# A change to a kernel

A Trainium2 kernel in Tile for eight cores. Each change is traced through the code before it is run; then its result is given, and at the end why.

## The inputs

From the reference program:

~~~python
D_MODEL = 2048
BATCH = 1
SEQ = 256
DEPTH = 2
N_META = 16
MIX_WIDTH = D_MODEL
V_DIM = 128
QK_NOPE = 128
QK_ROPE = 64
QK_DIM = QK_NOPE + QK_ROPE
ATT_HEADS = (MIX_WIDTH // 2) // V_DIM
ATT_WIDTH = ATT_HEADS * V_DIM
Q_LORA = 512
KV_LORA = 256
HY_WIDTH = MIX_WIDTH - ATT_WIDTH
HY_ORDER = 2
SHORT_CONV = 3
FILT_EMB = 33
FILT_BANDS = (FILT_EMB - 1) // 2
FILT_ORDER = 64
DECAY_TARGET = 1e-2
FAST_DECAY_PCT = 0.3
SLOW_DECAY_PCT = 1.5
D_FF = -(-8 * D_MODEL // (3 * 256)) * 256
ROPE_THETA = 10000.0
Q_BLOCK = 128
EPS = 1e-6
IN_COLS = Q_LORA + KV_LORA + QK_ROPE + (HY_ORDER + 1) * HY_WIDTH
kernel_name = 'hybrid_mla_hyena_encoder'
_drawn_inputs = setup_float32
def setup_float32(seed: int = 0) -> dict:
    key = jax.random.key(0)
    ks = jax.random.split(key, 32)
    def nrm(k, shape, scale):
        return jax.random.normal(k, shape, jnp.float32) * scale
    return {
        'x': nrm(ks[0], (BATCH, SEQ, D_MODEL), 1.0),
        'meta_tokens': nrm(ks[1], (N_META, D_MODEL), 1.0),
        'norm_mix_g': 1.0 + nrm(ks[2], (DEPTH, D_MODEL), 0.02),
        'w_in': nrm(ks[3], (DEPTH, D_MODEL, IN_COLS), D_MODEL ** -0.5),
        'q_lat_g': 1.0 + nrm(ks[4], (DEPTH, Q_LORA), 0.02),
        'kv_lat_g': 1.0 + nrm(ks[5], (DEPTH, KV_LORA), 0.02),
        'w_uq': nrm(ks[6], (DEPTH, Q_LORA, ATT_HEADS * QK_DIM), Q_LORA ** -0.5),
        'w_ukv': nrm(ks[7], (DEPTH, KV_LORA, ATT_HEADS * (QK_NOPE + V_DIM)), KV_LORA ** -0.5),
        'q_norm_g': 1.0 + nrm(ks[8], (DEPTH, QK_DIM), 0.02),
        'k_norm_g': 1.0 + nrm(ks[9], (DEPTH, QK_DIM), 0.02),
        'conv_w': nrm(ks[10], (DEPTH, SHORT_CONV, (HY_ORDER + 1) * HY_WIDTH), SHORT_CONV ** -0.5),
        'conv_b': nrm(ks[11], (DEPTH, (HY_ORDER + 1) * HY_WIDTH), 0.02),
        'filt_w1': nrm(ks[12], (DEPTH, FILT_EMB, FILT_ORDER), FILT_EMB ** -0.5),
        'filt_b1': nrm(ks[13], (DEPTH, FILT_ORDER), 0.1),
        'filt_freq1': 1.0 + nrm(ks[14], (DEPTH, FILT_ORDER), 0.1),
        'filt_w2': nrm(ks[15], (DEPTH, FILT_ORDER, FILT_ORDER), FILT_ORDER ** -0.5),
        'filt_b2': nrm(ks[16], (DEPTH, FILT_ORDER), 0.1),
        'filt_freq2': 1.0 + nrm(ks[17], (DEPTH, FILT_ORDER), 0.1),
        'filt_w3': nrm(ks[18], (DEPTH, FILT_ORDER, 2 * HY_WIDTH), FILT_ORDER ** -0.5),
        'hy_skip': nrm(ks[19], (DEPTH, HY_WIDTH), 1.0),
        'attn_out_g': 1.0 + nrm(ks[20], (DEPTH, ATT_WIDTH), 0.02),
        'hy_out_g': 1.0 + nrm(ks[21], (DEPTH, HY_WIDTH), 0.02),
        'w_out': nrm(ks[22], (DEPTH, MIX_WIDTH, D_MODEL), MIX_WIDTH ** -0.5),
        'norm_ffn_g': 1.0 + nrm(ks[23], (DEPTH, D_MODEL), 0.02),
        'w_gate': nrm(ks[24], (DEPTH, D_MODEL, D_FF), D_MODEL ** -0.5),
        'w_up': nrm(ks[25], (DEPTH, D_MODEL, D_FF), D_MODEL ** -0.5),
        'w_down': nrm(ks[26], (DEPTH, D_FF, D_MODEL), D_FF ** -0.5),
    }
def setup_float32(seed=0):
    import zlib
    import numpy as np
    out = dict(_drawn_inputs(seed))
    spreads = {}
    factors = {'q_lat_g': 4.885,
     'q_norm_g': 5.168,
     'k_norm_g': 4.579,
     'attn_out_g': 3.438,
     'hy_out_g': 3.797,
     'norm_ffn_g': 3.564}
    for name, (base, spread) in spreads.items():
        noise = np.random.default_rng([zlib.crc32(name.encode()), seed]).standard_normal(out[name].shape)
        drawn = base * np.exp(spread * noise) if base else spread * noise
        out[name] = __import__('jax').numpy.asarray(drawn.astype(out[name].dtype))
    for name, factor in factors.items():
        out[name] = (out[name] * factor).astype(out[name].dtype)
    return out
def setup_inputs():
    return {k: jnp.asarray(v).astype(jnp.bfloat16) for k, v in setup_float32(0).items()}
~~~

## The kernel

This version passes the check below. Parts that the changes do not touch are left out, as marked.

~~~python
import contextlib
import math
import ml_dtypes
import numpy as np
import concourse.bass as bass
from concourse import mybir
BF = mybir.dt.bfloat16
F32 = mybir.dt.float32
HF = mybir.dt.float16
ALU = mybir.AluOpType
AF = mybir.ActivationFunctionType
NC = 8
T = 272
NM = 16
D = 2048
KT = 16
DFF = 5632
FC = DFF // NC
EPS = 1e-6
NFR = 273
TB = [(0, 16), (16, 128), (144, 128)]
ALLMESH = ("core_a", "core_b", "hbm")
# ... lines 23 to 36 left out
def _bf(a):
    return np.ascontiguousarray(a).astype(ml_dtypes.bfloat16)
def _h(a):
    return np.ascontiguousarray(a).astype(np.float16)
def _f(a):
    return np.ascontiguousarray(a).astype(np.float32)
def _tables():
# ... lines 44 to 69 left out
    dec = np.exp(-tt[:, None] * dl[None, :])
    decay = np.zeros((NC, 128, 3, 128))
    for c in range(NC):
        for b, (o, m) in enumerate(TB):
            decay[c, :m, b] = dec[o : o + m, c * 128 : (c + 1) * 128]
    oneh = np.zeros((NC, 8, 1))
    for c in range(NC):
# ... lines 77 to 83 left out
    P = np.zeros((64, 128))
    for m in range(128):
        src = m if m < 64 else ((m - 64) + 32) % 64
        P[src, m] = 1.0
    Dd = np.zeros((128, 128))
    for i in range(128):
        for j in range(128):
            if i % 64 == j % 64:
                Dd[i, j] = 1.0
    return dict(fwd=_h(fwd), inv=_h(inv), rope=_f(rope), zT=_h(z.T), decay=_h(decay), oneh=_bf(oneh), mt=_f(mt),
                sel=_f(sel), P=_bf(P), Dd=_bf(Dd), ident=_bf(np.eye(128)), identh=_h(np.eye(128)), identf=_f(np.eye(128)))
def kernel(tc, ins, outs):
    nc = tc.nc
    out = outs[0]
    V, S, PE, SY, G = nc.vector, nc.scalar, nc.tensor, nc.sync, nc.gpsimd
    tab = _tables()
    dr = {k: nc.inline_tensor(v, name="tb_" + k) for k, v in tab.items()}
    ET = mybir.EngineType
    SYNC = mybir.DependencyInfo(mybir.DependencyClass.Sync, mybir.DependencyReason.DATA)
    SC = math.sqrt(192.0)
    TWO_PI = 2 * math.pi
    MAGIC = 1.5 * 2.0**23
# ... lines 106 to 113 left out
    ):
        early = contextlib.ExitStack()
        ep = early.enter_context(tc.sbuf_pool(name="early", bufs=1))
        late.enter_context(tc.manual_schedule(engines={ET.PE, ET.Activation, ET.DVE, ET.SP}))
        pid = nc.sync.partition_id()
        gpid = nc.gpsimd.partition_id()
        def psum(shape, dt=F32):
            full = pp.tile([128, 2048 // (4 if dt == F32 else 2)], dt, tag="ps", name="ps")
            return full[0 : shape[0], 0 : shape[1]]
        pace = []
        st = {"depth": 4}
        wsrc = ep.tile([128, 512], BF, name="wsrc")
        V.memset(wsrc[:], 0.0)
        st["warm"] = wsrc[:]
        wdst = pwp.tile([128, 512], F32, name="wdst")
        def warm(n, c=512):
            for _ in range(n):
                PE.matmul(wdst[:, 0:c], lhsT=st["warm"][:, 0:128], rhs=st["warm"][:, 0:c], start=True, stop=True)
        def wdma(dst, src, depth=None):
            depth = depth or st["depth"]
            i = SY.dma_start(out=dst, in_=src)
            if "gate" in st:
                tc.add_manual_dep(i.ins, st.pop("gate").ins.name, SYNC, reason="gate")
            if len(pace) >= depth:
                tc.add_manual_dep(i.ins, pace[-depth].ins.name, SYNC, reason="pace")
            pace.append(i)
            return i
        def const(name, shape, dt, src=None, eng=None, pool=None):
            t_ = (pool or cp).tile(shape, dt, name="c_" + name)
            (eng or SY).dma_start(out=t_[:], in_=src if src is not None else dr[name][:])
            return t_
        S.preload_act_table_set("natural_log_exp_and_others")
        prE = ep.tile([16, 128], BF, name="prE")
        SY.dma_start(out=prE[:], in_=ins["norm_mix_g"][0].rearrange("(k p) -> k p", p=128))
        xb = []
        xm = ep.tile([NM, D], BF, name="xm")
        for b in range(2):
            xt = ep.tile([128, D], BF, name=f"x{b}")
# ... lines 152 to 157 left out
        xm2 = ep.tile([128, 256], BF, name="xm2")
        SY.dma_start(out=xm2[:], in_=ins["meta_tokens"][:, :].rearrange("t (q c) -> (t q) c", q=8))
        mt = const("mt", [128, 16], F32, eng=G, pool=ep)
        ident = const("ident", [128, 128], BF, eng=G)
        identf = const("identf", [128, 128], F32, eng=G)
        prF = ep.tile([4, 128], BF, name="prF")
        for i, nm in enumerate(("filt_b1", "filt_freq1", "filt_b2", "filt_freq2")):
            G.dma_start(out=prF[i : i + 1, :], in_=ins[nm][:, :].rearrange("l k -> (l k)").unsqueeze(0))
        zT = const("zT", [33, T], HF, eng=G, pool=ep)
        fw1 = ep.tile([33, 2, 64], BF, name="fw1")
        G.dma_start(out=fw1[:], in_=ins["filt_w1"][:, :, :].rearrange("l k c -> k l c"))
        fw2 = ep.tile([128, 2, 64], BF, name="fw2")
# ... lines 170 to 173 left out
        def load_wl(l):
            wl = wp.tile([128, KT, 128], BF, tag="wl", name="wl")
            wi = w_in[l].rearrange("(k p) c -> p k c", p=128)
            for q in range(4):
                wdma(wl[:, q * 4 : q * 4 + 4], wi[:, q * 4 : q * 4 + 4, bass.ds(pid * 128, 128)])
            return wl
        def load_wh(l, j):
            wh = wp.tile([128, KT, 128], BF, tag=f"wh{j}", name="wh")
            wi = w_in[l].rearrange("(k p) c -> p k c", p=128)
            for q in range(4):
                wdma(wh[:, q * 4 : q * 4 + 4], wi[:, q * 4 : q * 4 + 4, bass.ds(pid * 128 + (832 + j * 1024), 128)])
            return wh
        def load_qkv(l):
            wq = wp.tile([128, 4, 256], BF, tag="wq", name="wq")
            src = ins["w_uq"][l].rearrange("(k p) c -> p k c", p=128)
            wdma(wq[:, :, 0:192], src)
            wdma(wq[:, :, 192:224], src[:, :, 160:192])
            wdma(wq[:, :, 224:256], src[:, :, 128:160])
            wkv = wp.tile([128, 2, 256], BF, tag="wkv", name="wkv")
            wdma(wkv[:], ins["w_ukv"][l].rearrange("(k p) c -> p k c", p=128))
            return wq, wkv
        def load_wo(l):
            wo = wp.tile([128, KT, 256], BF, tag="wo", name="wo")
            src = ins["w_out"][l].rearrange("(k p) c -> p k c", p=128)
            for q in (1, 0):
                for e in range(2):
                    sl = slice(q * 8 + e * 4, q * 8 + e * 4 + 4)
                    wdma(wo[:, sl], src[:, sl])
            return wo
        dpool = []
        def load_gu(l, lo, hi, ts):
            for c in range(lo, hi):
                pool = wp if c < 4 else dpool[0]
                t_ = pool.tile([128, 2, 2 * FC], BF, tag=f"gu{c}", name="gu", bufs=1)
                g_, u_ = (ins[nm][l, c * 256 : (c + 1) * 256, :].rearrange("(k p) c -> p k c", p=128) for nm in ("w_gate", "w_up"))
                wdma(t_[:, :, 0:FC], g_)
                wdma(t_[:, :, FC + 64 : 2 * FC], u_[:, :, 0:640])
                wdma(t_[:, :, FC : FC + 64], u_[:, :, 640:704])
                ts.append(t_)
        def load_down(l):
            ts = []
            wd = ins["w_down"][l].rearrange("(r q) c -> q r c", q=FC)
            for i in range(6):
                n = 128 if i < 5 else 64
                t_ = dpool[0].tile([n, NC, 256], BF, tag=f"wd{i}", name="wd", bufs=1)
                for e in range(2 if i < 5 else 1):
                    sl = slice(e * 4, e * 4 + 4) if i < 5 else slice(0, 8)
                    wdma(t_[:, sl], wd[i * 128 : i * 128 + n, sl])
                ts.append(t_)
            return ts
        prow = cp.tile([42, 128], BF, name="prow")
        V.memset(prow[:], 0.0)
        lgr = ep.tile([8, 2, 128], BF, name="lgr")
        V.memset(lgr[:], 1.0)
        own = bass.ds(pid * 128, 128)
        SY.dma_start(out=lgr[0:4], in_=ins["q_lat_g"][:, :].rearrange("l (k p) -> k l p", p=128))
        SY.dma_start(out=lgr[4:6], in_=ins["kv_lat_g"][:, :].rearrange("l (k p) -> k l p", p=128))
        oneh = const("oneh", [8, 1], BF, dr["oneh"][bass.ds(pid, 1), :, :].rearrange("o p f -> (o p) f"), pool=ep)
        Pm = const("P", [64, 128], BF)
        apid = nc.scalar.partition_id()
        aown = bass.ds(apid * 128, 128)
        S.dma_start(out=prow[0:18, :], in_=ins["conv_w"][:, :, :].rearrange("l k (j c) -> (l k j) c", j=3)[:, aown])
        S.dma_start(out=prow[18:24, :], in_=ins["conv_b"][:, :].rearrange("l (j c) -> (l j) c", j=3)[:, aown])
        S.dma_start(out=prow[24:26, :], in_=ins["attn_out_g"][:, :])
        S.dma_start(out=prow[26:28, :], in_=ins["hy_out_g"][:, :])
        S.dma_start(out=prow[28:32, :], in_=ins["norm_ffn_g"][:, :].rearrange("l (j p) -> (l j) p", p=128))
        S.dma_start(out=prow[32:34, :], in_=ins["norm_mix_g"][1, bass.ds(apid * 256, 256)].rearrange("(j p) -> j p", p=128))
        for i, nm in enumerate(("q_norm_g", "k_norm_g")):
            S.dma_start(out=prow[34 + 2 * i : 36 + 2 * i, :], in_=ins[nm][:, 0:128])
            S.dma_start(out=prow[38 + 2 * i : 40 + 2 * i, 0:64], in_=ins[nm][:, 128:192])
        WL = {0: load_wl(0)}
        WH = {0: {2: load_wh(0, 2)}}
        fw3 = kp.tile([128, 2, 128], BF, name="fw3")
        SY.dma_start(out=fw3[:], in_=ins["filt_w3"][:, :, :].rearrange("l k (j c) -> (l k) j c", j=2)[:, :, own])
        hsk = cp.tile([1, 2, 128], BF, name="hsk")
        SY.dma_start(out=hsk[:], in_=ins["hy_skip"][:, :].unsqueeze(0))
        WH[0][1] = load_wh(0, 1)
        decay = const("decay", [128, 3, 128], HF, dr["decay"][bass.ds(pid, 1)].rearrange("o p a b -> (o p) a b"), pool=kp)
        sel = const("sel", [8, 2, 128], F32)
        QKV = {0: load_qkv(0)}
        identh = const("identh", [128, 128], HF)
        fwd = cp.tile([128, 3, 2 * NFR], HF, name="c_fwd")
        SY.dma_start(out=fwd[0:16, 0, :], in_=dr["fwd"][0:16, 0, :])
        SY.dma_start(out=fwd[:, 1:3, :], in_=dr["fwd"][:, 1:3, :])
        Dm = const("Dd", [128, 128], BF)
        rope = const("rope", [128, T], F32)
        WH[0][0] = load_wh(0, 0)
        inv = const("inv", [91, 9, T], HF)
        xo = [ep.tile([n, 256], BF, name=f"xo{b}") for b, (o, n) in enumerate(TB)]
        SY.dma_start(out=xo[0][:], in_=ins["meta_tokens"][:, bass.ds(pid * 256, 256)])
        for b in range(2):
            SY.dma_start(out=xo[1 + b][:], in_=ins["x"][0, b * 128 : (b + 1) * 128, bass.ds(pid * 256, 256)])
        WO = {0: load_wo(0)}
        GU = {0: [], 1: []}
        WD = {}
        load_gu(0, 0, 4, GU[0])
        ones = cp.tile([128, 128], BF, name="ones")
        V.memset(ones[:], 1.0)
        onesf = cp.tile([128, 128], F32, name="onesf")
        V.memset(onesf[:], 1.0 / D)
        epst = {}
        for i, e in enumerate((EPS, 192.0 * EPS, 192.0 * EPS * EPS)):
            epst[e] = cp.tile([128, 1], F32, name=f"eps{i}")
            V.memset(epst[e][:], e)
        ones8 = {}
        for d in (2048, 1024):
            ones8[d] = cp.tile([8, 128], F32, name=f"ones8_{d}")
            V.memset(ones8[d][:], 1.0 / d)
        hg = bp.tile([128, NC, 2, T], HF, name="hg")
        hrow, lrow = (bp.tile([8, T], F32, name=n) for n in ("hrow", "lrow"))
        ayrow = bp.tile([8, 2 * T], F32, name="ayrow")
        acts = [bp.tile([128 if i < 5 else 64, NC, T], HF, name=f"act{i}") for i in range(6)]
        lat, mixA, mixY = acts[0:3]
        bufs = [hg, hrow, lrow, ayrow, *acts]
        h = bp.tile([128, 2, T], F32, name="h")
        hgk = lambda k: hg[:, k // 2, k % 2, :]
        with tc.collective(replica_groups=[list(range(8))], shared_outs=[b[:] for b in bufs], sems=56) as cc:
            sems = list(cc.sems)
            def gather(dst, src, pat="R p f -> S p R f"):
                s = sems.pop(0)
                inc = cc.remote_dma_broadcast_einops(dst, src, remote_sem=s, repeat=pat)
                cc.wait_inc(s, inc, acquire=[dst])
            def gather_row(dst, ps_row, o, n):
                r = kp.tile([1, T], F32, tag="row", name="row", bufs=2)
                S.copy(r[:, 0:n], ps_row)
                gather(dst[:, o : o + n], r[:, 0:n], "R p f -> S (R p) f")
            def rstd_from(ps, name, n=T, eps=EPS):
                r = kp.tile([128, T], F32, tag="rs" + name, name="rs")
                S.activation(r[:, 0:n], ps, AF.Ln, bias=epst[eps][:])
                st["last"] = S.activation(r[:, 0:n], r[:, 0:n], AF.Exp, scale=-0.5)
                return r[:, 0:n]
            def rows_rstd(rows, d, name, o=0, n=T):
                ps = psum([128, n])
                PE.matmul(ps, lhsT=ones8[d][:], rhs=rows[:, o : o + n], start=True, stop=True)
                return rstd_from(ps, name, n)
# ... lines 309 to 311 left out
            pfE = cp.tile([128, 16], F32, name="pfE")
# ... lines 313 to 316 left out
            for b in (1, 2, 0):
                src = xb[b] if b else xm2
                junk = ep.tile([128, D], BF, tag="junk", name="junk")
                ss[b] = ep.tile([128, 1], F32, name=f"ss{b}")
                S.activation(junk[:, 0 : src.shape[1]], src[:], AF.Square, accum_out=ss[b][:])
            for k in range(KT):
                pt = psum([128, T], BF)
                for b in (1, 0, 2):
                    o, n = TB[b]
                    if b == 2:
                        warm(4 if k == 0 else 1, 512 if k == 0 else 160)
                    PE.transpose(pt[:, o : o + n], xb[b][0:n, k * 128 : (k + 1) * 128], ident[0:n, 0:n])
                if k in (10, 12, 14):
                    S.mul(hgk(k), pt, pfE[:, k : k + 1])
                else:
                    V.tensor_scalar(hgk(k), pt, pfE[:, k : k + 1], None, ALU.mult)
                if k == 11:
                    for b, (o, n) in enumerate(TB):
                        dg = ep.tile([128, 128], F32, tag="dg", name="dg", bufs=3)
                        V.tensor_scalar(dg[:, 0:n], identf[:] if b else mt[:], ss[b][:], None, ALU.mult)
                        dgs.append(dg)
            for b, (o, n) in enumerate(TB):
                PE.matmul(psS0[:, o : o + n], lhsT=onesf[:], rhs=dgs[b][:, 0:n], start=True, stop=True)
            sB0 = rstd_from(psS0, "h")
            warm(1)
            pF = psum([128, 4], BF)
            PE.transpose(pF, prF[:], ident[0:4, 0:4])
            pfF = cp.tile([128, 4], F32, name="pfF")
            V.tensor_copy(pfF[:], pF)
            psz = psum([128, T])
            PE.matmul(psz, lhsT=fw1[:].rearrange("p a b -> p (a b)"), rhs=zT[:], start=True, stop=True)
            def sin_layer(ps, fr, b, last=False):
                x = ep.tile([128, T], F32, tag="sx", name="sx")
                V.tensor_scalar(x[:], ps, b, fr, ALU.add, ALU.mult)
                k = ep.tile([128, T], F32, tag="sk", name="sk")
                V.tensor_scalar(k[:], x[:], 1.0 / TWO_PI, MAGIC, ALU.mult, ALU.add)
                V.tensor_scalar(k[:], k[:], -MAGIC, None, ALU.add)
                V.scalar_tensor_tensor(x[:], k[:], -TWO_PI, x[:], ALU.mult, ALU.add)
                V.tensor_scalar(x[:], x[:], 3.1415925, -3.1415925, ALU.min, ALU.max)
                hh = kp.tile([128, T], HF, tag="sh", name="sh", bufs=1) if last else ep.tile([128, T], HF, tag="sh0", name="sh")
                S.activation(hh[:], x[:], AF.Sin)
                return hh
            h1 = sin_layer(psz, pfF[:, 1:2], pfF[:, 0:1])
            def filt2():
                ps = psum([128, T])
                PE.matmul(ps, lhsT=fw2[:].rearrange("p a b -> p (a b)"), rhs=h1[:], start=True, stop=True)
                st["h2"] = sin_layer(ps, pfF[:, 3:4], pfF[:, 2:3], True)
                S.preload_act_table_set("natural_log_exp_and_others")
                w3 = kp.tile([128, 2, 128], HF, name="w3sd")
                V.tensor_tensor(w3[:, 0, :], fw3[:, 0, :], fw3[:, 1, :], ALU.add)
                V.tensor_tensor(w3[:, 1, :], fw3[:, 0, :], fw3[:, 1, :], ALU.subtract)
                st["w3"] = w3
            def filt3(l):
                h2, w3 = st["h2"], st["w3"]
                rows = slice(l * 64, l * 64 + 64)
                if "zf" not in st:
                    st["zf"] = ep.tile([128, 3, 5, 128], HF, name="zf")
                hsd = st["zf"]
                for b, (o, n) in enumerate(TB):
                    ps = psum([128, 256])
                    PE.matmul(ps[0:n, :], lhsT=h2[rows, o : o + n], rhs=w3[rows].rearrange("p a b -> p (a b)"), start=True, stop=True)
                    for q in range(2):
                        V.tensor_tensor(hsd[0:n, b, 3 * q + l, :], ps[0:n, q * 128 : (q + 1) * 128], decay[0:n, b, :], ALU.mult)
                ps = psum([1, 128])
                PE.matmul(ps, lhsT=h2[rows, 0:1], rhs=fw3[rows, 0, :], start=True, stop=True)
                V.tensor_tensor(hsd[0:1, 0, l, :], ps, hsk[:, l, :], ALU.add)
            def dft_all(part):
                base = part * NFR
                pss = [psum([91, 384]) for _ in range(3)]
                for i in range(3):
                    for b, (o, n) in enumerate(TB):
                        PE.matmul(pss[i], lhsT=fwd[0:n, b, base + i * 91 : base + (i + 1) * 91],
                                  rhs=st["zf"][0:n, b, 2 * part : 2 * part + 3, :].rearrange("p a b -> p (a b)"), start=b == 0, stop=b == 2)
                return pss
            def dft_evac(part, pss):
                kk = cp.tile([91, 2, 384], F32, name=f"kk{part}")
                z = kp.tile([128, T], F32, tag="gt", name="gt", bufs=2)[0:91, :].bitcast(HF)[:, 0:384]
                zo, ko = (256, 0) if part == 0 else (0, 128)
                for i, ps in enumerate(pss):
                    S.copy(kk[:, :, i * 128 : (i + 1) * 128], ps[:, ko : ko + 256].rearrange("p (a b) -> p a b", a=2))
                    V.tensor_copy(z[:, i * 128 : (i + 1) * 128], ps[:, zo : zo + 128])
                st["K", part] = kk
                return z
            def params1():
                ps = psum([128, 42], BF)
                PE.transpose(ps, prow[:], ident[0:42, 0:42])
                pf = cp.tile([128, 42], F32, name="pf")
                V.tensor_copy(pf[:], ps)
                pr_ = cp.tile([64, 4], BF, name="pr_")
                V.tensor_copy(pr_[:], ps[0:64, 38:42])
                gqs = cp.tile([128, 2], F32, name="gqs")
                V.tensor_scalar(gqs[:], pf[:, 34:36], SC, None, ALU.mult)
                st.update(pf=pf, gq=gqs, pr_=pr_)
            def params2():
                pg = psum([128, 4])
                PE.matmul(pg, lhsT=Pm[:], rhs=st["pr_"][:], start=True, stop=True)
                gr = cp.tile([128, 4], F32, name="gr")
                V.tensor_scalar(gr[:, 0:2], pg[:, 0:2], SC, None, ALU.mult)
                V.tensor_copy(gr[:, 2:4], pg[:, 2:4])
                st.update(gr=gr)
            def latgain():
                ps = psum([128, 2])
                for l in range(2):
                    PE.matmul(ps[:, l : l + 1], lhsT=lgr[:, l, :], rhs=oneh[:], start=True, stop=True)
                lg = cp.tile([128, 2], F32, name="lg")
                V.tensor_copy(lg[:], ps)
                st["lg"] = lg
            def conv_diag(l):
                cd = wp.tile([128, 9, 128], BF, tag="cd", name="cd")
                for j in (2, 1, 0):
                    for t_ in range(3):
                        c = l * 9 + t_ * 3 + j
                        S.mul(cd[:, j * 3 + t_, :], ident[:], st["pf"][:, c : c + 1])
                st["cd"] = cd
            def own_residual():
                for j in range(2):
                    pt = psum([128, T], BF)
                    for b, (o, n) in enumerate(TB):
                        PE.transpose(pt[:, o : o + n], xo[b][:, j * 128 : (j + 1) * 128], ident[0:n, 0:n])
                    S.copy(h[:, j, :], pt)
            def mm(ps, lhs, rhs, n, start=True, stop=True):
                for k in range(n):
                    PE.matmul(ps, lhsT=lhs(k), rhs=rhs(k), start=start and k == 0, stop=stop and k == n - 1)
            def send_h(o, n, gcol):
                for j in range(2):
                    hs_ = kp.tile([128, T], HF, tag=f"hsnd{j}", name="hsnd", bufs=2)
                    S.mul(hs_[:, 0:n], h[:, j, o : o + n], gcol(j))
                    gather(hg[:, :, j, o : o + n], hs_[:, 0:n])
                for j in range(2):
                    q = kp.tile([128, T], BF, tag=f"hsq{j}", name="hsq")
                    S.activation(q[:, 0:n], h[:, j, o : o + n], AF.Square)
                    yield q[:, 0:n]
            def send_rows(halves):
                pr = psum([1, T])
                for qs, o, n in halves:
                    for j, q in enumerate(qs):
                        PE.matmul(pr[:, o : o + n], lhsT=ones[:, 0:1], rhs=q, start=j == 0, stop=j == 1)
                lo = min(o for _, o, _ in halves)
                gather_row(hrow, pr[:, lo:T], lo, T - lo)
            def mm_half(pairs, par):
                for ps, lhs, rhs in pairs:
                    for k in range(par, KT, 2):
                        PE.matmul(ps, lhsT=lhs(k), rhs=rhs(k), start=k == 0, stop=k == KT - 1)
            HV = [[(0, 144), (144, 128)], [(16, 128), (144, 128)]]
            def lat_row(sq):
                pr = psum([1, T])
                PE.matmul(pr, lhsT=ones[:, 0:1], rhs=sq[:], start=True, stop=True)
                gather_row(lrow, pr, 0, T)
            def layer(l):
                c0 = 16 * l
                NQ = T - c0
                QS = slice(c0, T)
                wl, wh = WL[l], WH[l]
                psL = psum([128, T])
                psV = psum([128, T])
                if l == 0:
                    latgain()
                    mm(psL, lambda k: wl[:, k, :], hgk, KT)
                else:
                    (o, n), (o2, n2) = (0, 144), (144, 128)
                    for o_, n_ in ((o, n), (o2, n2)):
# ... lines 478 to 482 left out
                        if o_ == o:
                            send_rows(st["rows"])
                            mm_half(pairs, 1)
                        else:
                            mm_half(pairs[0:1], 1)
                            sB = rows_rstd(hrow, 2048, "h")
# ... lines 489 to 491 left out
                raws = kp.tile([128, T], HF, tag="rawl", name="rawl")
                V.scalar_tensor_tensor(raws[:], psL, st["lg"][:, l : l + 1], sB, ALU.mult, ALU.mult)
                gather(lat[:], raws[:])
                raw = kp.tile([128, T], HF, tag="as", name="rawu", bufs=2)
                V.tensor_tensor(raw[:], psL, sB, ALU.mult)
                sq = kp.tile([128, T], BF, tag="sql", name="sql")
# ... lines 498 to 503 left out
                def up_of(j, ps):
                    up = kp.tile([128, T + 2], HF, tag=f"up{j}", name="up", bufs=1)
                    V.memset(up[:, 0:1], 0.0)
                    V.memset(up[:, T + 1 : T + 2], 0.0)
                    V.tensor_tensor(up[:, 1 : T + 1], ps, sB, ALU.mult)
                    return up
# ... lines 510 to 527 left out
                def x0_part(q):
                    for k in range(q * 4, q * 4 + 4):
                        PE.matmul(ps0, lhsT=wh[0][:, k, :], rhs=hgk(k), start=k == 0, stop=k == KT - 1)
# ... lines 531 to 536 left out
                def conv(j, up):
                    ps = psum([128, T])
                    mm(ps, lambda t_: cd[:, j * 3 + t_, :], lambda t_: up[:, t_ : t_ + T], 3)
                    return ps
# ... lines 541 to 544 left out
                x1c = kp.tile([128, T], F32, tag="x1c", name="x1c")
                S.activation(x1c[:], c1, AF.Identity, bias=cb(1))
                zz = kp.tile([128, T], HF, tag="zz", name="zz")
                V.scalar_tensor_tensor(zz[:], cV, cb(2), x1c[:], ALU.add, ALU.mult)
                pq1 = psum([128, NQ])
                mm(pq1, lambda k: wq[:, k, 128:256], lambda k: lat[:, k, QS], 4)
                pk = psum([128, T])
                PE.matmul(pk, lhsT=sel[:, 1, :], rhs=lrow[:], start=True, stop=True)
                sq0 = kp.tile([128, T], BF, tag="sq0", name="sq0", bufs=2)
                S.activation(sq0[:, 0:NQ], pq0, AF.Square)
                pt = psum([128, 384], HF)
                def zz_t():
                    for b, (o, n) in enumerate(TB):
                        PE.transpose(pt[0:n, b * 128 : (b + 1) * 128], zz[:, o : o + n], identh[:])
                    if l == 0:
                        zt = st["zf"][:, :, 2, :]
                    else:
                        zt = kp.tile([128, 3, 128], HF, tag="ztt", name="ztt")
                    V.tensor_copy(zt[0:16, 0, :], pt[0:16, 0:128])
                    V.tensor_copy(zt[:, 1:3, :], pt[:, 128:384].rearrange("p (a b) -> p a b", a=2))
                    return zt
                warm(1)
                if l == 0:
                    zz_t()
                skv = rstd_from(pk, "kv")
                sq1 = kp.tile([64, T], BF, tag="sq1", name="sq1", bufs=2)
                S.activation(sq1[:, 0:NQ], pq1[0:64, :], AF.Square)
                x0_part(0)
                if l:
                    ztt = zz_t()
                pss = psum([128, NQ])
                PE.matmul(pss, lhsT=sel[:, 0, :], rhs=lrow[:, QS], start=True, stop=False)
                PE.matmul(pss, lhsT=ones[:], rhs=sq0[:, 0:NQ], start=False, stop=False)
                PE.matmul(pss, lhsT=ones[0:64, :], rhs=sq1[:, 0:NQ], start=False, stop=True)
                if l:
                    x0_part(1)
                    warm(1)
                else:
                    fre = dft_all(0)
                qt = kp.tile([128, T], F32, tag="t1", name="qt")
                V.scalar_tensor_tensor(qt[:, 0:NQ], pq1, gqr, rope[:, QS], ALU.mult, ALU.mult)
                ckv = kp.tile([128, 2, T], HF, tag="ckv", name="ckv")
                for i in range(2):
                    V.tensor_tensor(ckv[:, i, :], lat[:, 4 + i, :], skv, ALU.mult)
                rq = rstd_from(pss, "q", NQ, 192.0 * EPS * EPS)
                sk1 = kp.tile([64, T], BF, tag="sq1", name="sk1", bufs=2)
                S.activation(sk1[:], lat[0:64, 6, :], AF.Square)
                pP = psum([128, T])
                PE.matmul(pP, lhsT=Pm[:], rhs=lat[0:64, 6, :], start=True, stop=True)
                tk = kp.tile([128, T], HF, tag="tk", name="tk")
                V.scalar_tensor_tensor(tk[:], pP, gkr, rope[:], ALU.mult, ALU.mult)
                prod = []
                def dft(part):
                    base = part * NFR
                    ps = psum([91, 384])
                    for i in range(3):
                        for b, (o, n) in enumerate(TB):
                            PE.matmul(ps[:, i * 128 : (i + 1) * 128], lhsT=fwd[0:n, b, base + i * 91 : base + (i + 1) * 91],
                                      rhs=ztt[0:n, b, :], start=b == 0, stop=b == 2)
                    return ps
                def dft_prod(part, z, w):
                    q, kk = (((0, 0), (3, 1)) if part == 0 else ((6, 1), (3, 0)))[w]
                    t_ = kp.tile([91, 3, 128], HF, tag=f"pr{part}{q}", name="pr")
                    V.tensor_tensor(t_[:].rearrange("p a b -> p (a b)"), z, st["K", kk][:, l, :], ALU.mult)
                    prod.append((t_, q))
                pk0 = psum([128, T])
                mm(pk0, lambda k: wkv[:, k, 0:128], lambda k: ckv[:, k, :], 2)
                sk0 = kp.tile([128, T], BF, tag="sq0", name="sk0", bufs=2)
                S.activation(sk0[:], pk0, AF.Square)
                qn0 = kp.tile([128, T], HF, tag="qn0", name="qn0")
                V.scalar_tensor_tensor(qn0[:, QS], pq0, gqn, rq, ALU.mult, ALU.mult)
                qn1 = kp.tile([128, T], HF, tag="qn1", name="qn1")
                V.tensor_tensor(qn1[:, QS], qt[:, 0:NQ], rq, ALU.mult)
                if l:
                    fre = dft(0)
                else:
                    fre = dft_evac(0, fre)
                    x0_part(1)
# ... lines 623 to 631 left out
                if l:
                    x0_part(2)
                    fim = dft(1)
                else:
                    fim = dft_all(1)
                kn0 = kp.tile([128, T], HF, tag="kn0", name="kn0")
                V.scalar_tensor_tensor(kn0[:], pk0, gkn, rk, ALU.mult, ALU.mult)
                kn1 = kp.tile([128, T], HF, tag="kn1", name="kn1")
# ... lines 640 to 644 left out
                def scores(o, n):
                    ps = psum([128, T])
                    PE.matmul(ps[0:n, :], lhsT=qn0[:, o : o + n], rhs=kn0[:], start=True, stop=False)
                    PE.matmul(ps[0:n, :], lhsT=qn1[:, o : o + n], rhs=kn1[:], start=False, stop=True)
                    mx = kp.tile([128, 1], F32, tag="mx", name="mx", bufs=3)
                    V.reduce_max(mx[0:n], ps[0:n, :], axis=mybir.AxisListType.X, negate=True)
                    pe_ = kp.tile([128, T], HF, tag="pe", name="pe", bufs=3)
                    sm = kp.tile([128, 1], F32, tag="sm", name="sm", bufs=3)
                    S.activation(pe_[0:n], ps[0:n, :], AF.Exp, bias=mx[0:n], accum_out=sm[0:n])
                    return (o, n), pe_, sm
                def diags(parts):
                    r = []
                    for (o, n), pe_, sm in parts:
                        rs = kp.tile([128, 1], F32, tag="rsm", name="rsm", bufs=3)
                        V.reciprocal(rs[0:n], sm[0:n])
                        dg = kp.tile([128, 128], HF, tag="dgp", name="dgp", bufs=3)
                        V.tensor_scalar(dg[0:n, 0:n], identh[0:n, 0:n], rs[0:n], None, ALU.mult)
                        r.append(((o, n), pe_, dg))
                    return r
                def attend1(ho, hn, parts):
                    pt = psum([128, 3 * 144])
                    for (o, n), pe_, dg in parts:
                        for kb, (ko, kn_) in enumerate(TB):
                            PE.matmul(pt[0:kn_, kb * 144 + o - ho : kb * 144 + o - ho + n], lhsT=pe_[0:n, ko : ko + kn_],
                                      rhs=dg[0:n, 0:n], start=True, stop=True)
                    PT = kp.tile([128, 3, 144], HF, tag="PT", name="PT", bufs=2)
                    S.copy(PT[0:16, 0, 0:hn], pt[0:16, 0:hn])
                    V.tensor_copy(PT[:, 1:3, 0:hn], pt[:, 144:432].rearrange("p (a b) -> p a b", a=2)[:, :, 0:hn])
                    return PT
                def attend2(ho, hn, PT):
                    po = psum([128, hn])
                    for i, kb in enumerate((1, 2, 0)):
                        kn_ = TB[kb][1]
                        PE.matmul(po, lhsT=vv[0:kn_, kb, :], rhs=PT[0:kn_, kb, 0:hn], start=i == 0, stop=i == 2)
                    as_ = kp.tile([128, T], HF, tag="as", name="as", bufs=2)
                    S.mul(as_[:, 0:hn], po, ag)
                    gather(mixA[:, :, ho : ho + hn], as_[:, 0:hn])
                    sq = kp.tile([128, T], BF, tag="sqa", name="sqa", bufs=2)
                    S.activation(sq[:, 0:hn], po, AF.Square)
                    return sq
                def attend_row(pr, sq, o, n):
                    PE.matmul(pr[:, o - c0 : o - c0 + n], lhsT=ones[:, 0:1], rhs=sq[:, 0:n], start=True, stop=True)
                (oA, nA), (oB, nB) = HV[l]
                dft_prod(1, fim, 0)
                qA = [(16, 128), (0, 16)] if l == 0 else [(16, 128)]
                rA = [scores(*q) for q in qA]
                psy = psum([128, NQ])
                def inverse(ks, first, last):
                    lst = [(prod[k], i) for k in ks for i in range(3)]
                    for c, ((t_, q), i) in enumerate(lst):
                        PE.matmul(psy, lhsT=t_[:, i, :], rhs=inv[:, q + i, QS], start=first and c == 0, stop=last and c == len(lst) - 1)
                if l == 0:
                    own_residual()
                    early.close()
                    st["warm"] = fwd[:, 1, 0:512]
                    dpool.append(late2.enter_context(tc.sbuf_pool(name="down", bufs=1, reuse_waits="tile")))
                    load_gu(0, 4, 7, GU[0])
                rB = scores(oB, nB)
                for q in range(3 if l else 2, 4):
                    x0_part(q)
                up0 = up_of(0, ps0)
                dft_prod(1, fim, 1)
                rA = diags(rA)
                vv = kp.tile([128, 3, 128], HF, tag="vv", name="vv")
# ... lines 709 to 714 left out
                x0c = kp.tile([128, T], F32, tag="x0c", name="x0c")
                S.activation(x0c[:], cX0, AF.Identity, bias=cb(0))
                inverse((0, 1, 2, 3), True, True)
                PTA = attend1(oA, nA, rA)
                yraw = kp.tile([128, T], F32, tag="x1c", name="yraw")
                V.tensor_tensor(yraw[:, 0:NQ], psy, x0c[:, QS], ALU.mult)
                ys = kp.tile([128, T], HF, tag="ys", name="ys")
# ... lines 722 to 726 left out
                warm(1)
                PTB = attend1(oB, nB, rB)
                prA = psum([1, NQ])
                attend_row(prA, sA, oA, nA)
                warm(2)
                sqy = kp.tile([128, T], BF, tag="sqy", name="sqy")
                S.activation(sqy[:, 0:NQ], yraw[:, 0:NQ], AF.Square)
                sB_ = attend2(oB, nB, PTB)
                pr = psum([1, NQ])
                PE.matmul(pr, lhsT=ones[:, 0:1], rhs=sqy[:, 0:NQ], start=True, stop=True)
                rows = kp.tile([1, 2 * T], F32, name="rows")
                S.copy(rows[:, 0:NQ], pr)
                warm(1)
                attend_row(prA, sB_, oB, nB)
                S.copy(rows[:, NQ : 2 * NQ], prA)
                gather(ayrow[:, 0 : 2 * NQ], rows[:, 0 : 2 * NQ], "R p f -> S (R p) f")
                warm(1)
                wo = WO[l]
                psYs = []
                for j in range(2):
                    ps = psum([128, NQ])
                    mm(ps, lambda r: wo[:, 8 + r, j * 128 : (j + 1) * 128], lambda r: mixY[:, r, QS], 8)
                    psYs.append(ps)
                syB = rows_rstd(ayrow, 1024, "q", 0, NQ)
                if l == 0:
                    st["gate"] = st["last"]
                    load_gu(0, 7, 8, GU[0])
                pend = []
                for hi, (o, n) in enumerate(HV[l]):
                    saB = rows_rstd(ayrow, 1024, "k", NQ + o - c0, n)
                    for j in range(2):
                        t1 = kp.tile([128, T], F32, tag="t1", name="t1")
                        V.tensor_tensor(t1[:, 0:n], psYs[j][:, o - c0 : o - c0 + n], syB[:, o - c0 : o - c0 + n], ALU.mult)
                        V.tensor_tensor(h[:, j, o : o + n], h[:, j, o : o + n], t1[:, 0:n], ALU.add)
                    for j in range(2):
                        ps = psum([128, n])
                        mm(ps, lambda r: wo[:, r, j * 128 : (j + 1) * 128], lambda r: mixA[:, r, o : o + n], 8)
                        t1 = kp.tile([128, T], F32, tag="t2", name="t2", bufs=2)
                        V.tensor_tensor(t1[:, 0:n], ps, saB, ALU.mult)
                        V.tensor_tensor(h[:, j, o : o + n], h[:, j, o : o + n], t1[:, 0:n], ALU.add)
                    pend.append((list(send_h(o, n, lambda j: col(28 + l * 2 + j))), o, n))
                warm(9)
                gu = GU[l]
                sF = None
                for i in range(6):
                    starts = [i * 128, FC + 64 + i * 128] if i < 5 else [640]
                    pg = [psum([128, NQ]) for _ in starts]
                    for o, n in HV[l] if i == 0 else [(c0, NQ)]:
                        pairs = [
                            (ps[:, o - c0 : o - c0 + n], lambda k, s_=s_: gu[k // 2][:, k % 2, s_ : s_ + 128], lambda k: hgk(k)[:, o : o + n])
                            for s_, ps in zip(starts, pg)
                        ]
                        if i == 0:
                            mm_half(pairs, 0)
                            if o != oB:
                                send_rows(pend)
                            mm_half(pairs, 1)
                        else:
                            for ps, lhs, rhs in pairs:
                                mm(ps, lhs, rhs, KT)
                    if sF is None:
                        sF = rows_rstd(hrow, 2048, "kv", c0, NQ)
                        if l == 0:
                            st["gate"] = st["last"]
                            st["depth"] = 3
                            WD[0] = load_down(0)
                            WL[1] = load_wl(1)
                            WH[1] = {j: load_wh(1, j) for j in (2, 1, 0)}
                            QKV[1] = load_qkv(1)
                            WO[1] = load_wo(1)
                    n = 128 if i < 5 else 64
                    gt, ut, th = (kp.tile([128, T], F32, tag=t_, name=t_, bufs=2)[:, 0:NQ] for t_ in ("gt", "ut", "th"))
                    V.tensor_tensor(gt, pg[0], sF, ALU.mult)
                    S.activation(th[0:n], gt[0:n], AF.Exp, scale=-1.0)
                    if i < 5:
                        V.tensor_tensor(ut, pg[1], sF, ALU.mult)
                        S.add(th[0:n], th[0:n], 1.0)
                    else:
                        S.copy(ut[0:64], gt[64:128])
                        S.add(th[0:n], th[0:n], 1.0)
                    V.tensor_tensor(gt[0:n], gt[0:n], ut[0:n], ALU.mult)
                    V.reciprocal(th[0:n], th[0:n])
                    av = kp.tile([128, T], HF, tag="av", name="av", bufs=2)
                    V.tensor_tensor(av[0:n, 0:NQ], gt[0:n], th[0:n], ALU.mult)
                    gather(acts[i][:, :, QS], av[0:n, 0:NQ])
                if l == 0:
                    conv_diag(1)
                    st["depth"] = 2
                    load_gu(1, 0, 8, GU[1])
                    st["depth"] = 3
                wd = WD[l]
                def down(pj, is_, o, n):
                    for i in is_:
                        for j in range(2):
                            mm(pj[j], lambda r: wd[i][:, r, j * 128 : (j + 1) * 128], lambda r: acts[i][:, r, o : o + n], 8, i == 0, i == 5)
                def down_t(ps, is_, o, n, c, w):
                    for i in is_:
                        mm(ps, lambda r: acts[i][:, r, o : o + n], lambda r: wd[i][:, r, c : c + w], 8, False, i == 5)
                def finish_half(pj, o, n):
                    for j in range(2):
                        V.tensor_tensor(h[:, j, o : o + n], h[:, j, o : o + n], pj[j], ALU.add)
                    return list(send_h(o, n, lambda j: col(32 + j))), o, n
                if l == 0:
                    (oA, nA), (oB, nB) = HV[0]
                    pA = [psum([128, nA]) for _ in range(2)]
                    pB = [psum([128, nB]) for _ in range(2)]
                    down(pA, range(5), oA, nA)
                    down(pB, range(3), oB, nB)
                    down(pA, [5], oA, nA)
                    rA = finish_half(pA, oA, nA)
                    down(pB, [3, 4, 5], oB, nB)
                    rB = finish_half(pB, oB, nB)
                    st["rows"] = [rA, rB]
                    warm(7)
                    WD[1] = load_down(1)
                else:
                    def start(ps, o, n, js):
                        for q, j in enumerate(js):
                            PE.matmul(ps[:, q * 128 : (q + 1) * 128], lhsT=h[:, j, o : o + n], rhs=identf[:], start=q == 0, stop=False)
                    def finish(ps, b, c, w):
                        ft = kp.tile([128, 256], BF, tag="ft", name="ft", bufs=3)
                        V.tensor_copy(ft[:, 0:w], ps)
                        gather(hg[:, :, b, c : c + w].bitcast(BF), ft[:, 0:w])
                    (oA, nA), (oB, nB) = HV[1]
                    pA = psum([128, 256])
                    pB = [psum([128, 128]) for _ in range(2)]
                    start(pA, oA, nA, (0, 1))
                    for j in range(2):
                        start(pB[j], oB, nB, (j,))
                    down_t(pA, range(5), oA, nA, 0, 256)
                    down_t(pB[0], range(4), oB, nB, 0, 128)
                    down_t(pA, [5], oA, nA, 0, 256)
                    finish(pA, 0, 0, 256)
                    down_t(pB[0], [4, 5], oB, nB, 0, 128)
                    finish(pB[0], 1, 0, 128)
                    down_t(pB[1], range(6), oB, nB, 128, 128)
                    finish(pB[1], 1, 128, 128)
            late2 = late
            layer(0)
# ... lines 866 to 872 left out
~~~

## The check

Each version is built for the chip and then run in the instruction-level simulator with its race detector on. The run must end, and the outputs must be finite and agree with the reference within bounds. A version can fail by a data race, a semaphore race, a deadlock, NaN or inf, wrong values, a read of memory that it has not written, or a refusal by the build. The simulator fills memory that was never written with NaN and refuses most reads of bytes that still belong to an earlier tile. Tile gives a tile its slot at its first write; tiles of one tag take their slots in the order in which the code first writes them, while other ready work may be reordered; a deadlock over slots is found when the kernel is built.

## Change 1, to the kernel above

~~~diff
--- before.py
+++ after.py
@@ -443,7 +443,7 @@
                     S.mul(hs_[:, 0:n], h[:, j, o : o + n], gcol(j))
                     gather(hg[:, :, j, o : o + n], hs_[:, 0:n])
                 for j in range(2):
-                    q = kp.tile([128, T], BF, tag=f"hsq{j}", name="hsq")
+                    q = kp.tile([128, T], BF, tag=f"hsq{j}", name="hsq", bufs=2)
                     S.activation(q[:, 0:n], h[:, j, o : o + n], AF.Square)
                     yield q[:, 0:n]
             def send_rows(halves):
@@ -567,6 +567,9 @@
                 if l == 0:
                     zz_t()
                 skv = rstd_from(pk, "kv")
+                if l:
+                    st["gate"] = st["last"]
+                    load_gu(1, 2, 7, GU[1])
                 sq1 = kp.tile([64, T], BF, tag="sq1", name="sq1", bufs=2)
                 S.activation(sq1[:, 0:NQ], pq1[0:64, :], AF.Square)
                 x0_part(0)
@@ -748,9 +751,8 @@
                     mm(ps, lambda r: wo[:, 8 + r, j * 128 : (j + 1) * 128], lambda r: mixY[:, r, QS], 8)
                     psYs.append(ps)
                 syB = rows_rstd(ayrow, 1024, "q", 0, NQ)
-                if l == 0:
-                    st["gate"] = st["last"]
-                    load_gu(0, 7, 8, GU[0])
+                st["gate"] = st["last"]
+                load_gu(l, 7, 8, GU[l])
                 pend = []
                 for hi, (o, n) in enumerate(HV[l]):
                     saB = rows_rstd(ayrow, 1024, "k", NQ + o - c0, n)
@@ -786,10 +788,10 @@
                                 mm(ps, lhs, rhs, KT)
                     if sF is None:
                         sF = rows_rstd(hrow, 2048, "kv", c0, NQ)
+                        st["gate"] = st["last"]
+                        st["depth"] = 3
+                        WD[l] = load_down(l)
                         if l == 0:
-                            st["gate"] = st["last"]
-                            st["depth"] = 3
-                            WD[0] = load_down(0)
                             WL[1] = load_wl(1)
                             WH[1] = {j: load_wh(1, j) for j in (2, 1, 0)}
                             QKV[1] = load_qkv(1)
@@ -812,8 +814,8 @@
                 if l == 0:
                     conv_diag(1)
                     st["depth"] = 2
-                    load_gu(1, 0, 8, GU[1])
-                    st["depth"] = 3
+                    load_gu(1, 0, 2, GU[1])
+                    st["depth"] = 4
                 wd = WD[l]
                 def down(pj, is_, o, n):
                     for i in is_:
@@ -838,7 +840,6 @@
                     rB = finish_half(pB, oB, nB)
                     st["rows"] = [rA, rB]
                     warm(7)
-                    WD[1] = load_down(1)
                 else:
                     def start(ps, o, n, js):
                         for q, j in enumerate(js):
~~~

### Trace

1. The hunks in order.
   - `send_h`: tags `hsq0` and `hsq1` in `kp` get `bufs=2`.
   - Layer 1 after `skv`: a new gate and `load_gu(1, 2, 7, GU[1])`, tags `gu2` to `gu6`.
   - After `syB`: the gate and `load_gu(l, 7, 8, GU[l])` now run in both layers, tag `gu7`.
   - After `sF`: gate, depth 3 and `WD[l] = load_down(l)` run in both layers, tags `wd0` to `wd5`.
   - End of the layer 0 FFN: `load_gu(1, 0, 2, GU[1])` in place of 0 to 8, and depth becomes 4.
   - End of layer 0: `WD[1] = load_down(1)` is removed.

2. Is the list `GU[1]` still in index order? `ts.append(t_)` gives chunks 0 and 1 at the end of layer 0. Chunks 2 to 6 follow after `skv` in layer 1, and 7 after `syB`. The reader is `gu[k // 2][:, k % 2, s_ : s_ + 128]`: k=0 uses entry 0, k=8 entry 4, k=15 entry 7. All eight entries exist by `gu = GU[l]`, which comes after the third call. In layer 0 the calls remain 0–4, 4–7 and 7–8, and the index is unchanged.

3. Is `WD[1]` present at its reader? `wd = WD[l]` stands after the six-pass FFN loop, and `load_down(l)` runs in its first pass, when `sF is None`. Both layers therefore have the key before the read. `dpool[0]` was filled in layer 0, so chunks 4 to 7 and the `wd` tiles of layer 1 find their pool.

4. Can the tile slots form a cycle? `gu2` to `gu6` have one slot each. The old tiles are last read by layer 0's FFN matmuls, which precede all layer 1 work on PE. `gu7` has the same last readers. The `wd` slots are last read by `down(pB, [3, 4, 5], oB, nB)` in layer 0. No new DMA waits for a reader that itself needs that DMA, so the cycle is absent.

5. Can a gate hold the SP queue for ever? `st["last"]` is the `Exp` inside `rstd_from`. For `skv` it needs `pk`, which needs `lrow` and `sel`. None needs chunks 2 to 6 of layer 1. For `syB` it needs `ayrow`, whose producers are attention and Hyena work that reads `wq`, `wkv`, `wh` and `cd`. These were queued in layer 0, ahead of the gated loads. For `sF` it needs `hrow`. The row send follows `mm_half(pairs, 0)` on PE, which reads all `gu` chunks including 7; chunk 7 is gated on `syB`, earlier, so it can land. `load_down(1)` is queued behind it and its first reader comes after the loop.

6. The first `wdma` of each call pops the gate, so none lingers. The pace dependency names `pace[-depth]`, always a DMA earlier in the same list. With depth 4 in the layer 1 calls and depth 3 from `sF`, every target is older than the waiter. This closes on `pace.append(i)` coming after the lookup.

7. Does the second `hsq` slot alter the reads? In `pend` both halves are listed before `send_rows(pend)`. With one slot the second half's `Square` would have to wait until PE has read the first half's squares; PE reads half A first in `for qs, o, n in halves`, so one slot is workable. With two slots that wait goes and the bytes read are unchanged. What remains is space: 544 bytes each for `hsq0` and `hsq1`, 1088 bytes per partition more.

8. Is there room for 1088 bytes? The pools `wp`, `cp`, `kp`, `bp` and, after `early.close()`, `down` are live together. The pool defaults are in left-out lines; one slot is taken where no `bufs` is printed, the least possible.
   - `wp`: `wl` 4096, `wh0..2` 12288, `wq` 2048, `wkv` 1024, `wo` 8192, `gu0..3` 22528, `cd` 2304. Total 52480.
   - `bp`: `hg` 8704, `hrow` and `lrow` 2176, `ayrow` 2176, six `act` tiles 26112, `h` 2176. Total 41344.
   - `down`: `gu4..7` 22528, six `wd` tiles 24576. Total 47104.

9. `cp`: `prow`, `ident`, `P`, `identh`, `Dd` and `ones` at 256 make 1536; `identf` and `onesf` 1024; `hsk` 512; `sel` 1024; `fwd` 3276; `rope` 1088; `inv` 4896; `ones8` 1024; two `kk` 6144; `pfE`, `pfF`, `pf`, `pr_`, `gqs`, `gr`, `lg` and the eps tiles 308. Total 20832, or 21056 with each tile rounded up to 32 bytes.

10. `kp` before the change:
   - `fw3` 512, `decay` 768, `row` 2176, `rs` under h, kv, q and k 4352, `sh` 544, `w3sd` 512: 8864.
   - `gt`, `ut`, `th` 6528, `hsnd` 2176, `hsq` 1088, `rawl` 544, `as` 1088, `sql` 544: 11968.
   - `up` 1644, `x1c` 1088, `zz` 544, `sq0` 1088, `ztt` 768, `sq1` 1088, `t1` 1088, `ckv` 1088, `tk` 544: 8940.
   - four `pr` tiles 3072, `qn` 1088, `kn` 1088, `pe` 1632, `mx`, `sm` and `rsm` 36, `dgp` 768, `PT` 1728: 9412.
   - `sqa` 1088, `vv` 768, `x0c` 1088, `ys` 544, `sqy` 544, `rows` 2176, `t2` 2176, `av` 1088, `ft` 1536: 11008.
   Total 50192, or 50528 rounded to 32 bytes.

11. The sum before the change is 52480 + 41344 + 47104 + 20832 + 50192 = 211952 bytes, or 212512 rounded. The SBUF page of the Trainium skill gives 224 KiB active less 16 KiB of DMA descriptor scratch, about 208 KiB or 212992 bytes. The passing kernel fits with 480 to 1040 bytes left. After the change the sum is 213040 unrounded and 213600 rounded, past 212992 by 48 or 608 bytes. Tiles in left-out lines can only add to this.

12. Does anything give the bytes back? No tile, tag or `bufs` is removed by the diff; `gu` and `wd` keep their tags at one slot. The `early` pool, roughly 30 KB, is smaller than `down`, so the peak is the later layout, where the excess falls.

13. Weighing: the moved loads close on list order, on the old readers preceding them and on acyclic gates. The one item that does not close is the extra `hsq` slots, which carry the total of printed tiles past the usable partition size. This would be met when the pools are laid out, before any simulation. The doubt is whether the builder's limit is exactly 212992 bytes. The forecast is a refusal for lack of space; should the limit be looser, the riskiest access is the late `gu` reload, which the tile release of layer 0's matmuls covers.

Verdict before the run: the build refuses it (chance of passing: 42 in 100).

### Result

The version was refused by the build.

~~~text
ValueError: Not enough space for pool "down" with 46 kb per partition, max_allocated=0 in MemoryType.SB. There was 45.25 kb per partition left
Pool allocated at kernel.py:786
~~~

## Trying a fix

Steps 7, 11 and 13 found it: pool "down" needs 46 kb, 45.25 kb is left, so 0.75 kb is missing. The two `hsq` slots cost 1.0625 kb; undoing one frees only 0.53 kb. The `bufs=2` line is the fault, and the moved loads need none of it.

~~~diff
--- before.py
+++ after.py
@@ -444,5 +444,5 @@
                     gather(hg[:, :, j, o : o + n], hs_[:, 0:n])
                 for j in range(2):
-                    q = kp.tile([128, T], BF, tag=f"hsq{j}", name="hsq", bufs=2)
+                    q = kp.tile([128, T], BF, tag=f"hsq{j}", name="hsq")
                     S.activation(q[:, 0:n], h[:, j, o : o + n], AF.Square)
                     yield q[:, 0:n]
~~~

Without the extra slots 46.3125 kb is left for the 46 kb pool, so it fits. The second half's `Square` again waits for PE to read the first half's squares. In layer 1 that PE work now also needs `gu7` and its predecessors, gated on earlier `Exp` results, so no cycle closes. The new risk is a fault in the moved loads that the refusal hid; their list order, pace targets and old readers all hold, so a pass is likely. Chance of passing: 88 in 100.

The patched version passed the check.

The run confirms that the pool now fits and that the moved loads pass with one slot per `hsq` tag; the patched version was not run on a chip. The patch cures the fault and gives up only the overlap of the second slots. The costs "1.0625 kb" and "0.53 kb" assume one slot as the left-out default of `kp`. "now also needs `gu7`" is false: this PE work stood behind matmuls that read `gu7` before the change too, and only the gate is new.

## Why change 1 failed

A pool must fit beside every pool that is live when it is laid out. `down` follows `early.close()`, so tiles in `early` do not count against it, while those in `kp` do. The moved loads keep their tags at one slot. Before the change about 320 bytes were spare, and that margin, with one slot for each `hsq` tag, protected the kernel.

On a chip. The build refuses this version, so no program exists and nothing reaches a chip.

The trace in hindsight. The forecast was right, and by the real cause. Steps 8 to 11 decided it. Step 9's "308" is false: 64+16+168+8+8+16+8+12 is 300, so the `cp` total is 20824, and step 11's "211952", "213040" and "48" become 211944, 213032 and 40. The rounded figures stand. Step 11's "480 to 1040 bytes left" is false too: the message implies about 320, and the overrun is 768 against the 608 computed. The one-slot default in step 8 was a guess; both results agree with it. The doubt whether the limit was looser is settled. Step 4 is loose on the `wd` slots: only `wd3` to `wd5` are last read by `down(pB, [3, 4, 5], oB, nB)`, while `wd0` to `wd2` are last read by `down(pB, range(3), oB, nB)`; both are in layer 0, so its conclusion is unchanged. The build stopped before the gates and the pacing could run; the patched version ran them and passed, which bears out steps 4 to 6 and the word in step 7 that one slot is workable.

To carry over. When a change adds bytes, by `bufs`, a new tag or a larger tile, to a pool that stays live while a large pool is opened later, add up the live pools in bytes at that later point, slot padding included; 1088 bytes decided this case.
